# A change to a kernel

A Trainium2 kernel in Tile. Each change is traced through the code before it is run; then its result is given, and at the end why.

## The inputs

From the reference program:

~~~python
D_MODEL = 1024
BATCH = 1
SEQ = 1024
DEPTH = 1
CHUNK = 64
CONV_DIM = D_MODEL // 2
CONV_WIDTH = 31
N_HEADS = 8
HEAD_DIM = 64
ATT_DIM = N_HEADS * HEAD_DIM
QBLOCK = 128
D_FF = ((8 * D_MODEL + 3 * 256 - 1) // (3 * 256)) * 256
EPS = 1e-6
IN_COLS = 2 * CONV_DIM + 3 * ATT_DIM + 2 * D_MODEL
kernel_name = "hybrid_conformer_conv_stickbreaking_block"
_drawn_inputs = setup_inputs
def setup_inputs(seed: int = 0) -> dict:
    key = jax.random.key(seed)
    ks = jax.random.split(key, 20)
    f32 = jnp.float32
    def w(k, shape, fan_in):
        return jax.random.normal(k, shape, f32) * (fan_in ** -0.5)
    def gain(k, n):
        return 1.0 + 0.05 * jax.random.normal(k, (n,), f32)
    def bias(k, n):
        return 0.02 * jax.random.normal(k, (n,), f32)
    return {
        'x': jax.random.normal(ks[0], (BATCH, SEQ, D_MODEL), f32),
        'norm_mix_pre': gain(ks[1], D_MODEL),
        'w_in': w(ks[2], (D_MODEL, IN_COLS), D_MODEL),
        'conv_dw_w': w(ks[3], (CONV_WIDTH, CONV_DIM), CONV_WIDTH),
        'conv_dw_b': bias(ks[4], CONV_DIM),
        'conv_ln_g': gain(ks[5], CONV_DIM),
        'conv_ln_b': bias(ks[6], CONV_DIM),
        'w_conv_branch': w(ks[7], (CONV_DIM, D_MODEL), CONV_DIM),
        'b_conv_branch': bias(ks[8], D_MODEL),
        'w_att_branch': w(ks[9], (ATT_DIM, D_MODEL), ATT_DIM),
        'w_out': w(ks[10], (D_MODEL, D_MODEL), D_MODEL),
        'norm_mix_post': gain(ks[11], D_MODEL),
        'norm_ffn_pre': gain(ks[12], D_MODEL),
        'w_ffn_up': w(ks[13], (D_MODEL, 2 * D_FF), D_MODEL),
        'w_ffn_down': w(ks[14], (D_FF, D_MODEL), D_FF),
        'norm_ffn_post': gain(ks[15], D_MODEL),
    }
def setup_inputs(seed=0):
    import zlib
    import numpy as np
    out = dict(_drawn_inputs(seed))
    spreads = {}
    factors = {'conv_ln_b': 4.867, 'b_conv_branch': 3.19}
    for name, (base, spread) in spreads.items():
        noise = np.random.default_rng([zlib.crc32(name.encode()), seed]).standard_normal(out[name].shape)
        drawn = base * np.exp(spread * noise) if base else spread * noise
        out[name] = __import__('jax').numpy.asarray(drawn.astype(out[name].dtype))
    for name, factor in factors.items():
        out[name] = (out[name] * factor).astype(out[name].dtype)
    return out
~~~

## The kernel

This version passes the check below.

~~~python
from contextlib import ExitStack
import concourse.bass as bass
import concourse.tile as tile
from concourse import mybir
from concourse._compat import with_exitstack
F32 = mybir.dt.float32
F32R = mybir.dt.float32r
BF16 = mybir.dt.bfloat16
AF = mybir.ActivationFunctionType
ALU = mybir.AluOpType
PSUM = bass.MemoryType.PSUM
DRAM = bass.MemoryType.DRAM
P = 128
S = 1024
D = 1024
NT = S // P
NK = D // P
HALF = 512
CONV_W = 31
NCB = 4
NH = 8
NFB = 22
RBUFS = 6
ABUFS = 4
SGT = 6
EPS = 1e-6
MASKED = -1e30
QSCALE = 0.125
VG, VF, VLG, VLB, VDB, VBB = 0, 8, 16, 20, 24, 28
NVEC = 36
@with_exitstack
def layer_kernel(ctx, tc, x, vecs, dww, gains, ident_d, mask_d, wv, wi, wbr, wo, wu, wd, out):
    nc = tc.nc
    PE, V, A, G, SP = nc.tensor, nc.vector, nc.scalar, nc.gpsimd, nc.sync
    def pool(name, bufs=1, **kw):
        return tc.tile_pool(name=name, bufs=bufs, reuse_waits="tile", **kw)
    const = ctx.enter_context(pool("const"))
    big = ctx.enter_context(pool("big"))
    wst = ctx.enter_context(pool("wst"))
    work = ctx.enter_context(pool("work"))
    drp = ctx.enter_context(tc.tile_pool(name="drp", bufs=1, space=DRAM))
    x1d = drp.tile([S, D], F32, name="x1d")
    ident = const.tile([P, P], F32, name="ident")
    mask = const.tile([P, P], F32, name="mask")
    vec = const.tile([P, NVEC], F32, name="vec")
    dw = const.tile([P, NCB, CONV_W], F32, name="dw")
    mhalf = const.tile([P, 1], F32, name="mhalf")
    hH = big.tile([P, NK, S], F32R, name="hH")
    hL = big.tile([P, NK, S], F32R, name="hL")
    def load_w(src, pl=None, bufs=2, n=1024, sub=None):
        pl = pl or wst
        raw = wst.tile([P, 1024], F32, name="wraw", tag="wraw", bufs=2)[:, 0:n]
        SP.dma_start(out=raw, in_=src)
        wh = pl.tile([P, n], F32R, name="wh", tag="wh", bufs=bufs)
        wl = pl.tile([P, n], F32R, name="wl", tag="wl", bufs=bufs)
        A.activation(out=wh, in_=raw, func=AF.Copy)
        (sub or G).tensor_tensor(out=wl, in0=raw, in1=wh.bitcast(F32), op=ALU.subtract)
        return wh, wl
    def mm3(ps, steps, first=True, last=True):
        n = len(steps)
        for j, (lh, ll, rh, rl) in enumerate(steps):
            PE.matmul(ps, lhsT=lh, rhs=rh, start=(first and j == 0), stop=False)
            PE.matmul(ps, lhsT=lh, rhs=rl, start=False, stop=False)
        for j, (lh, ll, rh, rl) in enumerate(steps):
            PE.matmul(ps, lhsT=ll, rhs=rh, start=False, stop=(last and j == n - 1))
    def dense_T(w, c, ps, rhs=None, nk=NK):
        wh, wl = w
        cs = slice(c * HALF, (c + 1) * HALF)
        steps = []
        for k in range(nk):
            ws = slice(k * P, (k + 1) * P)
            rh, rl = (hH[:, k, cs], hL[:, k, cs]) if rhs is None else (rhs[k][0][:, cs], rhs[k][1][:, cs])
            steps.append((wh[:, ws], wl[:, ws], rh, rl))
        mm3(ps, steps)
    def w4(nm):
        return work.tile([P, S + 32], F32, name=nm, tag="w4", bufs=3)
    def small(nm, n=1):
        return work.tile([P, n], F32, name=nm, tag=f"sm{n}", bufs=8)
    def power_of(ssq, scale, n=1):
        v = small("pv", n)
        V.tensor_scalar(out=v, in0=ssq, scalar1=scale, scalar2=EPS, op0=ALU.mult, op1=ALU.add)
        r = small("pr", n)
        G.tensor_tensor(out=r, in0=v, in1=mhalf if n == 1 else mhalf.broadcast_to([P, n]), op=ALU.pow)
        return r
    def transpose_split(psp, tag, src, tb):
        for half in range(2):
            tp = psp.tile([P, 4, P], F32, name="tp", tag=tag)
            for kk in range(4):
                k = half * 4 + kk
                PE.transpose(out=tp[:, kk, :], in_=src[:, k * P:(k + 1) * P], identity=ident)
            dst = (slice(None), slice(half * 4, half * 4 + 4), slice(tb * P, (tb + 1) * P))
            A.activation(out=hH[dst], in_=tp, func=AF.Copy)
            V.tensor_tensor(out=hL[dst], in0=tp, in1=hH[dst].bitcast(F32), op=ALU.subtract)
    mix_ctx = ExitStack()
    arp = mix_ctx.enter_context(pool("arp"))
    att_ctx = ExitStack()
    psz = att_ctx.enter_context(pool("psz", 3, space=PSUM))
    pst = att_ctx.enter_context(pool("pst", 2, space=PSUM))
    psa = att_ctx.enter_context(pool("psa", 1, space=PSUM))
    psd = att_ctx.enter_context(pool("psd", 2, space=PSUM))
    vtp = att_ctx.enter_context(pool("vtp"))
    def v_block(ws, tb):
        ps = psd.tile([P, HALF], F32, name="psv", tag="d")
        steps = []
        for k in range(NK):
            wh, wl = ws[k // 4]
            c = slice((k % 4) * 256, (k % 4) * 256 + 256)
            steps.append((hH[:, k, tb * P:(tb + 1) * P], hL[:, k, tb * P:(tb + 1) * P], wh[:, c], wl[:, c]))
        n = len(steps)
        for j, (lh, ll, rh, rl) in enumerate(steps):
            PE.matmul(ps[:, 0:256], lhsT=lh, rhs=rh, start=(j == 0), stop=False)
            PE.matmul(ps[:, 0:256], lhsT=lh, rhs=rl, start=False, stop=False)
            PE.matmul(ps[:, 0:256], lhsT=ll, rhs=rh, start=False, stop=(j == n - 1))
        v = vtp.tile([P, 4, P], F32R, name="vt", tag="vt", bufs=8)
        src = ps[:, 0:256].rearrange("p (h d) -> p h d", d=64)
        A.activation(out=v[:, :, 0:64], in_=src, func=AF.Copy)
        V.tensor_tensor(out=v[:, :, 64:128], in0=src, in1=v[:, :, 0:64].bitcast(F32), op=ALU.subtract)
        return v
    vts = []
    with pool("prep") as pp:
        gpre = pp.tile([P, D], F32, name="gpre")
        wvt = []
        G.memset(mhalf, -0.5)
        xts = {}
        def pre(tb):
            xt = w4("xt")[:, 0:D]
            parts = [slice(0, HALF), slice(HALF, D)] if tb == 0 else [slice(0, D)]
            for cs in parts:
                SP.dma_start(out=xt[:, cs], in_=x[tb * P:(tb + 1) * P, cs])
            if tb == 0:
                SP.dma_start(out=ident, in_=ident_d)
                SP.dma_start(out=gpre, in_=gains[0:1, :].broadcast_to([P, D]))
            junk = pp.tile([P, D], BF16, name="junk", tag="junk", bufs=1)
            sst = small("sst", 2)
            for n, cs in enumerate(parts):
                A.activation(out=junk[:, cs], in_=xt[:, cs], func=AF.Square, accum_out=sst[:, n:n + 1])
            ssq = sst[:, 0:1]
            if tb == 0:
                ssq = small("ssq")
                V.tensor_tensor(out=ssq, in0=sst[:, 0:1], in1=sst[:, 1:2], op=ALU.add)
            r = power_of(ssq, 1.0 / D)
            for cs in parts:
                V.scalar_tensor_tensor(out=xt[:, cs], in0=xt[:, cs], scalar=r, in1=gpre[:, cs], op0=ALU.mult, op1=ALU.mult)
            xts[tb] = xt
        pre(0)
        for tb in range(NT):
            if tb == 0:
                wvt.append(load_w(wv[0, 0], pp, sub=V))
            if tb + 1 < NT:
                pre(tb + 1)
            transpose_split(psz, "z", xts[tb], tb)
            if tb == 0:
                wvt.append(load_w(wv[0, 1], pp, sub=V))
            else:
                vts.append(v_block(wvt, tb - 1))
        vts.append(v_block(wvt, NT - 1))
    SP.dma_start(out=mask, in_=mask_d)
    SP.dma_start(out=vec, in_=vecs)
    SP.dma_start(out=dw, in_=dww)
    ap_ = att_ctx.enter_context(pool("attp"))
    att_raw = [arp.tile([P, S], F32, name=f"ar{p}", tag="ar", bufs=4) for p in range(4)]
    qfix = []
    for n in range(2):
        q = ap_.tile([P, HALF + 4], F32, name=f"qf{n}", tag=f"qf{n}")
        G.memset(q[:, HALF:HALF + 1], 1.0)
        qfix.append(q)
    qturn = [0]
    def k_tiles():
        return [ap_.tile([P, S], F32R, name="kst", tag="kq", bufs=6) for _ in range(2)]
    def k_chunk(w, ks, c):
        cs = slice(c * HALF, (c + 1) * HALF)
        ps = psd.tile([P, HALF], F32, name="psk", tag="d")
        dense_T(w, c, ps)
        for par in range(2):
            t = ks[par]
            r = slice(par * 64, par * 64 + 64)
            o = slice(64 - par * 64, 128 - par * 64)
            A.activation(out=t[r, cs], in_=ps[r, :], func=AF.Copy)
            V.tensor_tensor(out=t[o, cs], in0=ps[r, :], in1=t[r, cs].bitcast(F32), op=ALU.subtract)
    def q_tiles():
        return [ap_.tile([P, S], F32R, name="qh", tag="kq", bufs=6) for _ in range(2)], ap_.tile([P, S], F32R, name="ql", tag="ql", bufs=2)
    def q_chunk(w, qs, c):
        cs = slice(c * HALF, (c + 1) * HALF)
        ps = psd.tile([P, HALF], F32, name="psq", tag="d")
        dense_T(w, c, ps)
        qh, ql = qs
        for par in range(2):
            th = qh[par]
            r = slice(par * 64, par * 64 + 64)
            o = slice(64 - par * 64, 128 - par * 64)
            A.activation(out=th[r, cs], in_=ps[r, :], func=AF.Copy, scale=QSCALE)
            SP.dma_start(out=th[o, cs].bitcast(F32), in_=th[r, cs].bitcast(F32))
            V.scalar_tensor_tensor(out=ql[r, cs], in0=ps[r, :], scalar=QSCALE, in1=th[r, cs].bitcast(F32), op0=ALU.mult, op1=ALU.subtract)
    def chunk(par, qk, i, c, n, diag, pad, carry):
        ks, (qhs, ql) = qk
        kst, qh = ks[par], qhs[par]
        r = slice(par * 64, par * 64 + 64)
        ts_ = slice(i * P, (i + 1) * P)
        nn = max(n, 256)
        z = psz.tile([P, HALF], F32, name="z", tag="z")
        cs = slice(c * HALF, c * HALF + nn)
        PE.matmul(z[:, 0:nn], lhsT=qh[:, ts_], rhs=kst[:, cs], start=True, stop=False)
        PE.matmul(z[:, 0:nn], lhsT=ql[r, ts_], rhs=kst[r, cs], start=False, stop=True)
        if diag:
            V.tensor_tensor(out=z[:, n - P:n], in0=z[:, n - P:n], in1=mask, op=ALU.add)
        sg = ap_.tile([P, HALF], F32, name="sg", tag="sg", bufs=3)
        q = qfix[qturn[0] % len(qfix)]
        qturn[0] += 1
        R = ap_.tile([P, HALF + 8], F32, name="R", tag="R", bufs=RBUFS)
        A.activation(out=q[:, 0:n], in_=z[:, 0:n], func=AF.Sigmoid, scale=-1.0)
        A.activation(out=sg[:, 0:n], in_=z[:, 0:n], func=AF.Sigmoid)
        if diag:
            d = q[:, 0:n][:, ::-1]
            V.tensor_tensor_scan(out=R[:, 3:3 + n][:, ::-1], data0=d, data1=d, initial=1.0, op0=ALU.mult, op1=ALU.bypass)
            G.memset(R[:, 3 + n:4 + n + pad], 0.0)
            V.tensor_tensor(out=R[:, 4:3 + n], in0=sg[:, 0:n - 1], in1=R[:, 4:3 + n], op=ALU.mult)
        else:
            d = q[:, 1:n + 1][:, ::-1]
            V.tensor_tensor_scan(out=R[:, 4:4 + n][:, ::-1], data0=d, data1=d, initial=carry, op0=ALU.mult, op1=ALU.bypass)
            G.tensor_tensor(out=R[:, 4:4 + n], in0=sg[:, 0:n], in1=R[:, 4:4 + n], op=ALU.mult)
        return R
    def rows_of(h, m, qk):
        rows = []
        for ii in range(2):
            i = 2 * m + ii
            n_all = (i + 1) * P
            pad = P if ii == 0 else 0
            if n_all > HALF:
                r1 = chunk(h % 2, qk, i, 1, n_all - HALF, True, pad, None)
                r0 = chunk(h % 2, qk, i, 0, HALF, False, 0, r1[:, 3:4])
                rows.append((r0, r1))
            else:
                rows.append((chunk(h % 2, qk, i, 0, n_all, True, pad, None), None))
        return rows
    pend = []
    avs = [None]
    def av_step(h, m, b, aH, aL, vt):
        if m % 2 == 0 and b == 0:
            avs[0] = psa.tile([P, HALF], F32, name="av", tag="av")
        av = avs[0][:, (m % 2) * 256:(m % 2) * 256 + 256]
        hh = h % 4
        for jj in range(2):
            j = 2 * b + jj
            PE.matmul(av, lhsT=vt[j][:, hh, :], rhs=aH[:, jj, :], start=(j == 0), stop=False)
            PE.matmul(av, lhsT=vt[j][:, hh, :], rhs=aL[:, jj, :], start=False, stop=(j == 2 * m + 1))
        if m % 2 == 1 and b == m:
            cs = slice((m // 2) * HALF, (m // 2 + 1) * HALF)
            o = slice((h % 2) * 64, (h % 2) * 64 + 64)
            tmp = ap_.tile([64, HALF], F32, name="avt", tag="avt", bufs=1)
            A.activation(out=tmp, in_=avs[0][64:128, :], func=AF.Copy)
            V.tensor_tensor(out=att_raw[h // 2][o, cs], in0=avs[0][0:64, :], in1=tmp, op=ALU.add)
    def drain(keep):
        while len(pend) > keep:
            av_step(*pend.pop(0))
    def weigh(h, m, rows, vt, mid=None):
        for b in range(m + 1):
            tp = pst.tile([P, 2, 2, P], F32, name="tpa", tag="tp")
            for jj in range(2):
                j = 2 * b + jj
                for ii in range(2):
                    src = rows[ii][j // 4]
                    o = 4 + (j % 4) * P
                    PE.transpose(out=tp[:, jj, ii, :], in_=src[:, o:o + P], identity=ident)
            aH = ap_.tile([P, 2, 256], F32R, name="aH", tag="aH", bufs=ABUFS)
            aL = ap_.tile([P, 2, 256], F32R, name="aL", tag="aL", bufs=ABUFS)
            tpf = tp.rearrange("p a b c -> p a (b c)")
            A.activation(out=aH, in_=tpf, func=AF.Copy)
            V.tensor_tensor(out=aL, in0=tpf, in1=aH.bitcast(F32), op=ALU.subtract)
            pend.append((h, m, b, aH, aL, vt))
            drain(1)
            if mid and b == 1:
                mid()
    fills = {}
    def at(idx, fn, *args):
        fills.setdefault(idx, []).append((fn, args))
    wts, pairs = {}, {}
    def load_pair(pr, what):
        wts[what] = load_w(wi[(12 if what == "k" else 8) + pr])
        if what == "k":
            pairs[pr] = ([ap_.tile([P, S], F32R, name="kst", tag=f"k{j}", bufs=1 + j) for j in range(2)], None)
        else:
            qh = [ap_.tile([P, S], F32R, name="qh", tag=f"q{j}", bufs=1 + j) for j in range(2)]
            pairs[pr] = (pairs[pr][0], (qh, ap_.tile([P, S], F32R, name="ql", tag="ql", bufs=2)))
    def pair_chunk(pr, what, c):
        (k_chunk if what == "k" else q_chunk)(wts[what], pairs[pr][what == "q"], c)
    def load_v2(kk):
        wts[f"v{kk}"] = load_w(wv[1, kk])
    def v2_block(tb):
        vts2.append(v_block([wts["v0"], wts["v1"]], tb))
    us = []
    def load_glu(cb, what):
        wts[what] = load_w(wi[{"g": 4, "a": 0, "t": 28}[what] + cb])
        if what == "g":
            u = w4("u")
            G.memset(u[:, 0:CONV_W - 1], 0.0)
            us.append(u)
    def glu_chunk(cb, what, c, bank):
        ps = bank("psg")
        dense_T(wts[what], c, ps)
        dst = us[cb][:, CONV_W - 1 + c * HALF:CONV_W - 1 + (c + 1) * HALF]
        if what == "g":
            A.activation(out=dst, in_=ps, func=AF.Sigmoid)
        else:
            V.tensor_tensor(out=dst, in0=ps, in1=dst, op=ALU.mult)
    def bank_d(nm):
        return psd.tile([P, HALF], F32, name=nm, tag="d")
    vts2 = []
    load_pair(0, "k")
    load_pair(0, "q")
    pair_chunk(0, "k", 0)
    pair_chunk(0, "q", 0)
    at(0, pair_chunk, 0, "k", 1)
    at(1, pair_chunk, 0, "q", 1)
    for pr, (l0, l1, c0, c1, c2, c3) in ((1, (2, 3, 4, 6, 8, 9)), (2, (10, 11, 12, 13, 14, 15)), (3, (19, 20, 21, 23, 24, 25))):
        at(l0, load_pair, pr, "k")
        at(l1, load_pair, pr, "q")
        at(c0, pair_chunk, pr, "k", 0)
        at(c1, pair_chunk, pr, "q", 0)
        at(c2, pair_chunk, pr, "k", 1)
        at(c3, pair_chunk, pr, "q", 1)
    at(15, load_v2, 0)
    at(16, load_v2, 1)
    at(17, drain, 0)
    for tb in range(NT):
        at(17 + (tb + 1) // 3, v2_block, tb)
    fills[19].sort(key=lambda f: f[0] is load_pair)
    at(25, load_glu, 0, "g")
    at(26, load_glu, 0, "a")
    at(26, glu_chunk, 0, "g", 0, bank_d)
    at(27, glu_chunk, 0, "g", 1, bank_d)
    at(28, load_glu, 1, "g")
    at(28, glu_chunk, 0, "a", 0, bank_d)
    at(29, glu_chunk, 0, "a", 1, bank_d)
    at(30, load_glu, 1, "a")
    at(30, glu_chunk, 1, "g", 0, bank_d)
    at(31, glu_chunk, 1, "g", 1, bank_d)
    at(32, load_glu, 0, "t")
    at(32, glu_chunk, 1, "a", 0, bank_d)
    prev = None
    for idx in range(4 * NH + 1):
        cur = None
        if idx < 4 * NH:
            h, m = idx // 4, idx % 4
            cur = (h, m, rows_of(h, m, pairs[h // 2]))
        for fn, args in fills.get(idx, []):
            fn(*args)
        if prev:
            mid = (lambda: glu_chunk(1, "a", 1, bank_d)) if cur is None else None
            weigh(*prev, vts if prev[0] < 4 else vts2, mid)
        prev = cur
    drain(0)
    att_ctx.close()
    ps8 = ctx.enter_context(pool("ps8", 8, space=PSUM))
    def bank(nm):
        return ps8.tile([P, HALF], F32, name=nm, tag="d")
    with pool("mix") as mp:
        ones = mp.tile([P, P], F32, name="ones")
        avg = mp.tile([P, P], F32, name="avg")
        G.memset(ones, 1.0)
        G.memset(avg, 1.0 / 512.0)
        attHL = []
        accs = []
        merged = []
        dwq = []
        csums = []
        def dw_ops(cb):
            acc = arp.tile([P, S], F32, name="acc", tag="ar", bufs=4)
            accs.append(acc)
            u = us[cb]
            def first():
                V.tensor_scalar(out=acc, in0=u[:, 0:S], scalar1=dw[:, cb, 0:1], scalar2=vec[:, VDB + cb:VDB + cb + 1], op0=ALU.mult, op1=ALU.add)
            def tap(kk):
                V.scalar_tensor_tensor(out=acc, in0=u[:, kk:kk + S], scalar=dw[:, cb, kk:kk + 1], in1=acc, op0=ALU.mult, op1=ALU.add)
            def total():
                if cb == 1:
                    csums.append(w4("csum")[:, 0:S])
                if cb in (1, 2):
                    G.tensor_tensor(out=csums[0], in0=accs[0] if cb == 1 else csums[0], in1=acc, op=ALU.add)
            dwq.append((first, ()))
            for kk in range(1, CONV_W):
                dwq.append((tap, (kk,)))
            dwq.append((total, ()))
        def pump(n):
            for _ in range(min(n, len(dwq))):
                fn, args = dwq.pop(0)
                fn(*args)
        def att_split(pr):
            th = mp.tile([P, S], F32R, name="attH", tag="hl", bufs=8)
            tl = mp.tile([P, S], F32R, name="attL", tag="hl", bufs=8)
            A.activation(out=th, in_=att_raw[pr], func=AF.Copy)
            V.tensor_tensor(out=tl, in0=att_raw[pr], in1=th.bitcast(F32), op=ALU.subtract)
            attHL.append((th, tl))
        branch = [(1, d) for d in range(NK)] + [(0, d) for d in range(NK)]
        bq = []
        def next_branch():
            if not bq:
                bq.append(load_w(wbr[branch[0]], mp, n=512))
                branch.pop(0)
            w = bq.pop(0)
            if branch:
                bq.append(load_w(wbr[branch[0]], mp, n=512))
                branch.pop(0)
            return w
        def gate_sig(w, c):
            pg = bank("pg")
            dense_T(w, c, pg)
            sgt = mp.tile([P, HALF], F32, name="sgt", tag="sgt", bufs=SGT)
            A.activation(out=sgt, in_=pg, func=AF.Sigmoid)
            return sgt
        order = [("t", 0), ("t", 1), ("g", 2), ("a", 2), ("t", 2), ("t", 3), ("g", 3), ("a", 3), ("t", 4), ("t", 5), ("t", 6), ("t", 7)] + [("c", d) for d in range(NK)]
        base = {"a": 0, "g": 4, "t": 28, "c": 20}
        wq = [wts["t"]]
        pos = [1]
        def next_w():
            w = wq.pop(0)
            if pos[0] < len(order):
                kind, j = order[pos[0]]
                if kind == "g":
                    load_glu(j, "g")
                    wq.append(wts["g"])
                else:
                    wq.append(load_w(wi[base[kind] + j]))
                pos[0] += 1
            return w
        for pr in range(4):
            att_split(pr)
            if pr == 0:
                dw_ops(0)
                pump(3)
            if pr == 1:
                dw_ops(1)
        for kind, j in order:
            if kind == "c":
                break
            w = next_w()
            if kind == "t":
                w2 = next_branch()
                mg = mp.tile([P, S], F32, name="mg", tag="mg", bufs=8)
                for c in range(2):
                    cs = slice(c * HALF, (c + 1) * HALF)
                    sgt = gate_sig(w, c)
                    pb = bank("pb")
                    dense_T(w2, c, pb, attHL, 4)
                    V.tensor_tensor(out=mg[:, cs], in0=pb, in1=sgt, op=ALU.mult)
                    pump(8)
                merged.append(mg)
            else:
                wts[kind] = w
                for c in range(2):
                    glu_chunk(j, kind, c, bank)
                    pump(4)
                if kind == "a":
                    dw_ops(j)
        pump(1000)
        csum = csums[0]
        def diagonal(s):
            dg = w4("dg")[:, 0:S]
            V.tensor_tensor(out=dg.rearrange("p (t q) -> p t q", q=P), in0=ident.unsqueeze(1).broadcast_to([P, NT, P]), in1=s.unsqueeze(2).broadcast_to([P, NT, P]), op=ALU.mult)
            return dg
        def spread(mat, dg):
            res = [bank("sp0"), bank("sp1")]
            for c in range(2):
                PE.matmul(res[c], lhsT=mat, rhs=dg[:, c * HALF:(c + 1) * HALF], start=True, stop=True)
            return res
        gates = [[] for _ in range(NK)]
        gw = [None]
        def gate_half(d, c):
            if c == 0:
                gw[0] = next_w()
            gates[d].append(gate_sig(gw[0], c))
        for c in range(2):
            cs = slice(c * HALF, (c + 1) * HALF)
            V.tensor_tensor(out=csum[:, cs], in0=csum[:, cs], in1=accs[3][:, cs], op=ALU.add)
        mean = spread(avg, csum)
        gate_half(0, 0)
        sqs = []
        for cb in range(NCB):
            for c in range(2):
                cs = slice(c * HALF, (c + 1) * HALF)
                V.tensor_tensor(out=accs[cb][:, cs], in0=accs[cb][:, cs], in1=mean[c], op=ALU.subtract)
            sq = w4("sq")[:, 0:S]
            A.activation(out=sq, in_=accs[cb], func=AF.Square)
            sqs.append(sq)
            if cb == 1:
                G.tensor_tensor(out=sqs[1], in0=sqs[0], in1=sqs[1], op=ALU.add)
        V.tensor_tensor(out=sqs[3], in0=sqs[2], in1=sqs[3], op=ALU.add)
        V.tensor_tensor(out=sqs[3], in0=sqs[1], in1=sqs[3], op=ALU.add)
        gate_half(0, 1)
        gate_half(1, 0)
        pv = bank("pv")
        for tb in range(NT):
            PE.matmul(pv[:, tb:tb + 1], lhsT=sqs[3][:, tb * P:(tb + 1) * P], rhs=avg[:, 0:1], start=True, stop=True)
        dgr = diagonal(power_of(pv[:, 0:NT], 1.0, NT))
        gate_half(1, 1)
        rs = spread(ones, dgr)
        yHL = []
        for cb in range(NCB):
            for c in range(2):
                cs = slice(c * HALF, (c + 1) * HALF)
                V.tensor_tensor(out=accs[cb][:, cs], in0=accs[cb][:, cs], in1=rs[c], op=ALU.mult)
            g_, b_ = vec[:, VLG + cb:VLG + cb + 1], vec[:, VLB + cb:VLB + cb + 1]
            sy = w4("sy")[:, 0:S]
            A.activation(out=sy, in_=accs[cb], func=AF.Sigmoid, scale=g_, bias=b_)
            A.activation(out=accs[cb], in_=accs[cb], func=AF.Identity, scale=g_, bias=b_)
            V.tensor_tensor(out=sy, in0=accs[cb], in1=sy, op=ALU.mult)
            th = mp.tile([P, S], F32R, name="yH", tag="hl", bufs=8)
            tl = mp.tile([P, S], F32R, name="yL", tag="hl", bufs=8)
            A.activation(out=th, in_=sy, func=AF.Copy)
            V.tensor_tensor(out=tl, in0=sy, in1=th.bitcast(F32), op=ALU.subtract)
            yHL.append((th, tl))
        def conv_out(d):
            w2 = next_branch()
            for c in range(2):
                cs = slice(c * HALF, (c + 1) * HALF)
                pb = bank("pb")
                dense_T(w2, c, pb, yHL, 4)
                sgt = gates[d][c]
                V.scalar_tensor_tensor(out=sgt, in0=pb, scalar=vec[:, VBB + d:VBB + d + 1], in1=sgt, op0=ALU.add, op1=ALU.mult)
                V.tensor_tensor(out=merged[d][:, cs], in0=merged[d][:, cs], in1=sgt, op=ALU.add)
        def merge_split(d):
            for c in range(2):
                cs = slice(c * HALF, (c + 1) * HALF)
                A.activation(out=hH[:, d, cs], in_=merged[d][:, cs], func=AF.Copy)
                V.tensor_tensor(out=hL[:, d, cs], in0=merged[d][:, cs], in1=hH[:, d, cs].bitcast(F32), op=ALU.subtract)
        wos = []
        ahead = SGT // 2
        for d in range(2, ahead):
            gate_half(d, 0)
            gate_half(d, 1)
        for d in range(NK):
            conv_out(d)
            if d + ahead < NK:
                gate_half(d + ahead, 0)
                gate_half(d + ahead, 1)
                if d + ahead == NK - 1:
                    for k in range(2):
                        wos.append(load_w(wo[k]))
                    for dd in range(d + 1):
                        merge_split(dd)
            else:
                merge_split(d)
    mix_ctx.close()
    wdp = ctx.enter_context(pool("wdp"))
    ffw = []
    def load_up(f, kind):
        ffw.append(load_w(wu[f + kind * NFB], wdp if f == 0 else wst))
    with pool("outp") as op_:
        gpost = op_.tile([P, D], F32, name="gpost")
        gffn = op_.tile([P, D], F32, name="gffn")
        def load_o(k):
            wos.append(load_w(wo[k], op_, bufs=6))
        def out_steps(tb, e, ds, pb):
            tsl, es = slice(tb * P, (tb + 1) * P), slice(e * HALF, (e + 1) * HALF)
            for d in ds:
                PE.matmul(pb, lhsT=hH[:, d, tsl], rhs=wos[d][0][:, es], start=(d == 0), stop=False)
                PE.matmul(pb, lhsT=hL[:, d, tsl], rhs=wos[d][0][:, es], start=False, stop=False)
                PE.matmul(pb, lhsT=hH[:, d, tsl], rhs=wos[d][1][:, es], start=False, stop=(d == NK - 1))
        pos_ = {}
        for k in range(2, NK):
            load_o(k)
        SP.dma_start(out=gpost, in_=gains[1:2, :].broadcast_to([P, D]))
        SP.dma_start(out=gffn, in_=gains[2:3, :].broadcast_to([P, D]))
        for tb in range(3):
            pos_[tb] = [bank("po"), bank("po")]
        for d in range(NK):
            for tb in range(3):
                for e in range(2):
                    out_steps(tb, e, [d], pos_[tb][e])
        normed = {}
        def post(tb):
            tsl = slice(tb * P, (tb + 1) * P)
            xt = op_.tile([P, D], F32, name="xr", tag="xr", bufs=3)
            SP.dma_start(out=xt, in_=x[tsl, :])
            sst = small("sst", 2)
            for e in range(2):
                junk = op_.tile([P, D], BF16, name="junk", tag="junk", bufs=1)
                A.activation(out=junk[:, 0:HALF], in_=pos_[tb][e], func=AF.Square, accum_out=sst[:, e:e + 1])
            ssq = small("ssq")
            V.tensor_tensor(out=ssq, in0=sst[:, 0:1], in1=sst[:, 1:2], op=ALU.add)
            r = power_of(ssq, 1.0 / D)
            x1 = w4("x1")[:, 0:D]
            for e in range(2):
                es = slice(e * HALF, (e + 1) * HALF)
                V.scalar_tensor_tensor(out=x1[:, es], in0=pos_[tb][e], scalar=r, in1=gpost[:, es], op0=ALU.mult, op1=ALU.mult)
            V.tensor_tensor(out=x1, in0=x1, in1=xt, op=ALU.add)
            SP.dma_start(out=x1d[tsl, :], in_=x1)
            junk = op_.tile([P, D], BF16, name="junk", tag="junk", bufs=1)
            ssq = small("ssq")
            A.activation(out=junk, in_=x1, func=AF.Square, accum_out=ssq)
            r2 = power_of(ssq, 1.0 / D)
            V.scalar_tensor_tensor(out=xt, in0=x1, scalar=r2, in1=gffn, op0=ALU.mult, op1=ALU.mult)
            normed[tb] = xt
        for tb in range(3):
            post(tb)
        for tb in range(3, NT):
            pos_[tb] = [bank("po"), bank("po")]
            for e in range(2):
                out_steps(tb, e, range(NK), pos_[tb][e])
            transpose_split(ps8, "d", normed[tb - 3], tb - 3)
            post(tb)
            if tb == 4:
                load_up(0, 0)
                load_up(0, 1)
        def up_mm(w, c):
            ps = bank("pf")
            dense_T(w, c, ps)
            return ps
        transpose_split(ps8, "d", normed[NT - 3], NT - 3)
        lead = [up_mm(ffw[0], 0), up_mm(ffw[1], 0)]
        for tb in range(NT - 2, NT):
            transpose_split(ps8, "d", normed[tb], tb)
    groups = [[0]] + [[f, f + 1] for f in range(1, NFB - 3, 2)] + [[NFB - 3, NFB - 2, NFB - 1]]
    with pool("ffn") as fp:
        gpo = fp.tile([P, D], F32, name="gpo")
        facc = [fp.tile([P, D], F32, name=f"facc{tb}") for tb in range(NT)]
        fact, fdn = {}, {}
        def up(f):
            wg, wup = ffw.pop(0), ffw.pop(0)
            aH = fp.tile([P, S], F32R, name="fH", tag="fH", bufs=3)
            aL = fp.tile([P, S], F32R, name="fL", tag="fL", bufs=3)
            for c in range(2):
                cs = slice(c * HALF, (c + 1) * HALF)
                if f == 0 and c == 0:
                    pg, pu = lead
                else:
                    pg = up_mm(wg, c)
                    if c == 1 and f + 1 < NFB:
                        load_up(f + 1, 0)
                    pu = up_mm(wup, c)
                sl = fp.tile([P, HALF], F32, name="sl", tag="sl", bufs=3)
                A.activation(out=sl, in_=pg, func=AF.Silu)
                V.tensor_tensor(out=sl, in0=pu, in1=sl, op=ALU.mult)
                A.activation(out=aH[:, cs], in_=sl, func=AF.Copy)
                V.tensor_tensor(out=aL[:, cs], in0=sl, in1=aH[:, cs].bitcast(F32), op=ALU.subtract)
            if f + 1 < NFB:
                load_up(f + 1, 1)
            fact[f] = (aH, aL)
        def load_down(f):
            fdn[f] = load_w(wd[f], fp, bufs=1) if f == NFB - 1 else load_w(wd[f], wdp)
        def down_part(tb, e, fs, grp, pb):
            tsl, es = slice(tb * P, (tb + 1) * P), slice(e * HALF, (e + 1) * HALF)
            mm3(pb, [(fact[f][0][:, tsl], fact[f][1][:, tsl], fdn[f][0][:, es], fdn[f][1][:, es]) for f in fs], first=fs[0] == grp[0], last=fs[-1] == grp[-1])
        def squares(tb):
            xt = w4("x1r")[:, 0:D]
            SP.dma_start(out=xt, in_=x1d[tb * P:(tb + 1) * P, :])
            sst = small("sst", 2)
            for e in range(2):
                es = slice(e * HALF, (e + 1) * HALF)
                junk = fp.tile([P, HALF], BF16, name="junk", tag="junk", bufs=1)
                A.activation(out=junk, in_=facc[tb][:, es], func=AF.Square, accum_out=sst[:, e:e + 1])
            ssq = small("ssq")
            V.tensor_tensor(out=ssq, in0=sst[:, 0:1], in1=sst[:, 1:2], op=ALU.add)
            return tb, xt, power_of(ssq, 1.0 / D)
        def finish(tb, xt, r):
            tsl = slice(tb * P, (tb + 1) * P)
            for e in range(2):
                es = slice(e * HALF, (e + 1) * HALF)
                V.scalar_tensor_tensor(out=facc[tb][:, es], in0=facc[tb][:, es], scalar=r, in1=gpo[:, es], op0=ALU.mult, op1=ALU.mult)
                (G if tb < NT - 2 or (e == 0 and tb == NT - 2) else V).tensor_tensor(out=facc[tb][:, es], in0=facc[tb][:, es], in1=xt[:, es], op=ALU.add)
                SP.dma_start(out=out[tsl, es], in_=facc[tb][:, es])
        def down(gi):
            grp = groups[gi]
            final = gi == len(groups) - 1
            lead_banks = {}
            done = []
            cells = [(tb, e) for tb in range(NT) for e in range(2)]
            if final:
                for cell in cells[:4]:
                    lead_banks[cell] = bank("pfd")
                    down_part(*cell, grp[:-1], grp, lead_banks[cell])
            for tb, e in cells:
                es = slice(e * HALF, (e + 1) * HALF)
                if (tb, e) in lead_banks:
                    pb = lead_banks[(tb, e)]
                    down_part(tb, e, grp[-1:], grp, pb)
                else:
                    pb = bank("pfd")
                    down_part(tb, e, grp, grp, pb)
                if gi == 0:
                    V.tensor_copy(out=facc[tb][:, es], in_=pb)
                else:
                    V.tensor_tensor(out=facc[tb][:, es], in0=pb, in1=facc[tb][:, es], op=ALU.add)
                if final and e == 1:
                    done.append(squares(tb))
                    if len(done) > 1:
                        finish(*done.pop(0))
            if final:
                finish(*done.pop(0))
        SP.dma_start(out=gpo, in_=gains[3:4, :].broadcast_to([P, D]))
        for gi, grp in enumerate(groups):
            for f in grp:
                up(f)
                if f == grp[0]:
                    if gi:
                        down(gi - 1)
                    for ff in grp:
                        load_down(ff)
        down(len(groups) - 1)
def kernel(**inputs):
    import numpy as np
    import concourse.bacc as bacc
    from concourse.bass_utils import run_bass_kernel_spmd
    g = {k: np.asarray(v) for k, v in inputs.items()}
    def blocks(w, n):
        kk = w.shape[0] // P
        return np.ascontiguousarray(w.reshape(kk, P, n, P).transpose(2, 1, 0, 3)).reshape(n, P, kk * P)
    def cols(v):
        return v.reshape(-1, P).T
    w_in = g["w_in"]
    vecs = np.concatenate([cols(g[n]) for n in ("norm_mix_pre", "norm_ffn_pre", "conv_ln_g", "conv_ln_b", "conv_dw_b", "b_conv_branch")], axis=1)
    dww = g["conv_dw_w"].T.reshape(NCB, P, CONV_W).transpose(1, 0, 2)
    gains = np.stack([g[n] for n in ("norm_mix_pre", "norm_mix_post", "norm_ffn_pre", "norm_ffn_post")])
    wv = w_in[:, 2048:2560].reshape(2, 4, P, 2, 256).transpose(3, 0, 2, 1, 4).reshape(2, 2, P, 1024)
    idx = np.arange(P)
    mask = np.where(idx[None, :] >= idx[:, None], MASKED, 0.0)
    arrays = {
        "x": g["x"].reshape(S, D),
        "vecs": vecs,
        "dww": dww,
        "gains": gains,
        "ident": np.eye(P, dtype=np.float32),
        "mask": mask.astype(np.float32),
        "wv": wv,
        "wi": blocks(w_in, 36),
        "wbr": np.stack([blocks(g["w_conv_branch"], 8), blocks(g["w_att_branch"], 8)]),
        "wo": g["w_out"].reshape(NK, P, D),
        "wu": blocks(g["w_ffn_up"], 2 * NFB),
        "wd": g["w_ffn_down"].reshape(NFB, P, D),
    }
    nc = bacc.Bacc("TRN2", target_bir_lowering=False, num_devices=1)
    in_map, args = {}, []
    for name, a in arrays.items():
        a = np.ascontiguousarray(a)
        in_map[f"in_{name}"] = a
        args.append(nc.dram_tensor(f"in_{name}", a.shape, mybir.dt.from_np(a.dtype), kind="ExternalInput").ap())
    args.append(nc.dram_tensor("out_0", (S, D), F32, kind="ExternalOutput").ap())
    with tile.TileContext(nc) as tc:
        layer_kernel(tc, *args)
    r = run_bass_kernel_spmd(nc, [in_map], core_ids=[0])
    return r.results[0]["out_0"].reshape(1, S, D)
~~~

## The check

Each version is built for the chip and then run in the instruction-level simulator with its race detector on. The run must end, and the outputs must be finite and agree with the reference within bounds. A version can fail by a data race, a semaphore race, a deadlock, NaN or inf, wrong values, a read of memory that it has not written, or a refusal by the build. The simulator fills memory that was never written with NaN and refuses most reads of bytes that still belong to an earlier tile. Tile gives a tile its slot at its first write; tiles of one tag take their slots in the order in which the code first writes them, while other ready work may be reordered; a deadlock over slots is found when the kernel is built.

## Change 1, to the kernel above

~~~diff
--- before.py
+++ after.py
@@ -26,6 +26,7 @@
 EPS = 1e-6
 MASKED = -1e30
 QSCALE = 0.125
+ROOT = 1.0 / 32.0
 VG, VF, VLG, VLB, VDB, VBB = 0, 8, 16, 20, 24, 28
 NVEC = 36
 @with_exitstack
@@ -76,9 +77,12 @@
         return work.tile([P, S + 32], F32, name=nm, tag="w4", bufs=3)
     def small(nm, n=1):
         return work.tile([P, n], F32, name=nm, tag=f"sm{n}", bufs=8)
-    def power_of(ssq, scale, n=1):
+    def power_of(ms, n=1, other=None):
         v = small("pv", n)
-        V.tensor_scalar(out=v, in0=ssq, scalar1=scale, scalar2=EPS, op0=ALU.mult, op1=ALU.add)
+        if other is None:
+            V.tensor_scalar(out=v, in0=ms, scalar1=EPS, scalar2=None, op0=ALU.add)
+        else:
+            V.tensor_scalar(out=v, in0=ms, scalar1=other, scalar2=EPS, op0=ALU.add, op1=ALU.add)
         r = small("pr", n)
         G.tensor_tensor(out=r, in0=v, in1=mhalf if n == 1 else mhalf.broadcast_to([P, n]), op=ALU.pow)
         return r
@@ -122,37 +126,39 @@
         wvt = []
         G.memset(mhalf, -0.5)
         xts = {}
-        def pre(tb):
-            xt = w4("xt")[:, 0:D]
-            parts = [slice(0, HALF), slice(HALF, D)] if tb == 0 else [slice(0, D)]
-            for cs in parts:
-                SP.dma_start(out=xt[:, cs], in_=x[tb * P:(tb + 1) * P, cs])
+        def parts_of(tb):
+            return [slice(0, HALF), slice(HALF, D)] if tb == 0 else [slice(0, D)]
+        def fetch(tb):
+            xts[tb] = w4("xt")[:, 0:D]
+            for cs in parts_of(tb):
+                SP.dma_start(out=xts[tb][:, cs], in_=x[tb * P:(tb + 1) * P, cs])
             if tb == 0:
                 SP.dma_start(out=ident, in_=ident_d)
                 SP.dma_start(out=gpre, in_=gains[0:1, :].broadcast_to([P, D]))
+        def pre(tb):
+            if tb > 1:
+                fetch(tb)
+            xt = xts[tb]
+            parts = parts_of(tb)
             junk = pp.tile([P, D], BF16, name="junk", tag="junk", bufs=1)
             sst = small("sst", 2)
             for n, cs in enumerate(parts):
-                A.activation(out=junk[:, cs], in_=xt[:, cs], func=AF.Square, accum_out=sst[:, n:n + 1])
-            ssq = sst[:, 0:1]
-            if tb == 0:
-                ssq = small("ssq")
-                V.tensor_tensor(out=ssq, in0=sst[:, 0:1], in1=sst[:, 1:2], op=ALU.add)
-            r = power_of(ssq, 1.0 / D)
+                A.activation(out=junk[:, cs], in_=xt[:, cs], func=AF.Square, scale=ROOT, accum_out=sst[:, n:n + 1])
+            r = power_of(sst[:, 0:1], 1, sst[:, 1:2] if tb == 0 else None)
             for cs in parts:
                 V.scalar_tensor_tensor(out=xt[:, cs], in0=xt[:, cs], scalar=r, in1=gpre[:, cs], op0=ALU.mult, op1=ALU.mult)
-            xts[tb] = xt
+        fetch(0)
         pre(0)
-        for tb in range(NT):
-            if tb == 0:
-                wvt.append(load_w(wv[0, 0], pp, sub=V))
+        fetch(1)
+        transpose_split(psz, "z", xts[0], 0)
+        wvt.append(load_w(wv[0, 0], pp, sub=V))
+        pre(1)
+        wvt.append(load_w(wv[0, 1], pp, sub=V))
+        for tb in range(1, NT):
             if tb + 1 < NT:
                 pre(tb + 1)
             transpose_split(psz, "z", xts[tb], tb)
-            if tb == 0:
-                wvt.append(load_w(wv[0, 1], pp, sub=V))
-            else:
-                vts.append(v_block(wvt, tb - 1))
+            vts.append(v_block(wvt, tb - 1))
         vts.append(v_block(wvt, NT - 1))
     SP.dma_start(out=mask, in_=mask_d)
     SP.dma_start(out=vec, in_=vecs)
@@ -490,7 +496,7 @@
         pv = bank("pv")
         for tb in range(NT):
             PE.matmul(pv[:, tb:tb + 1], lhsT=sqs[3][:, tb * P:(tb + 1) * P], rhs=avg[:, 0:1], start=True, stop=True)
-        dgr = diagonal(power_of(pv[:, 0:NT], 1.0, NT))
+        dgr = diagonal(power_of(pv[:, 0:NT], NT))
         gate_half(1, 1)
         rs = spread(ones, dgr)
         yHL = []
@@ -574,10 +580,8 @@
             sst = small("sst", 2)
             for e in range(2):
                 junk = op_.tile([P, D], BF16, name="junk", tag="junk", bufs=1)
-                A.activation(out=junk[:, 0:HALF], in_=pos_[tb][e], func=AF.Square, accum_out=sst[:, e:e + 1])
-            ssq = small("ssq")
-            V.tensor_tensor(out=ssq, in0=sst[:, 0:1], in1=sst[:, 1:2], op=ALU.add)
-            r = power_of(ssq, 1.0 / D)
+                A.activation(out=junk[:, 0:HALF], in_=pos_[tb][e], func=AF.Square, scale=ROOT, accum_out=sst[:, e:e + 1])
+            r = power_of(sst[:, 0:1], 1, sst[:, 1:2])
             x1 = w4("x1")[:, 0:D]
             for e in range(2):
                 es = slice(e * HALF, (e + 1) * HALF)
@@ -586,8 +590,8 @@
             SP.dma_start(out=x1d[tsl, :], in_=x1)
             junk = op_.tile([P, D], BF16, name="junk", tag="junk", bufs=1)
             ssq = small("ssq")
-            A.activation(out=junk, in_=x1, func=AF.Square, accum_out=ssq)
-            r2 = power_of(ssq, 1.0 / D)
+            A.activation(out=junk, in_=x1, func=AF.Square, scale=ROOT, accum_out=ssq)
+            r2 = power_of(ssq)
             V.scalar_tensor_tensor(out=xt, in0=x1, scalar=r2, in1=gffn, op0=ALU.mult, op1=ALU.mult)
             normed[tb] = xt
         for tb in range(3):
@@ -647,10 +651,10 @@
             for e in range(2):
                 es = slice(e * HALF, (e + 1) * HALF)
                 junk = fp.tile([P, HALF], BF16, name="junk", tag="junk", bufs=1)
-                A.activation(out=junk, in_=facc[tb][:, es], func=AF.Square, accum_out=sst[:, e:e + 1])
-            ssq = small("ssq")
-            V.tensor_tensor(out=ssq, in0=sst[:, 0:1], in1=sst[:, 1:2], op=ALU.add)
-            return tb, xt, power_of(ssq, 1.0 / D)
+                A.activation(out=junk, in_=facc[tb][:, es], func=AF.Square, scale=ROOT, accum_out=sst[:, e:e + 1])
+            return tb, xt, sst
+        def root(tb, xt, sst):
+            return tb, xt, power_of(sst[:, 0:1], 1, sst[:, 1:2])
         def finish(tb, xt, r):
             tsl = slice(tb * P, (tb + 1) * P)
             for e in range(2):
@@ -662,7 +666,7 @@
             grp = groups[gi]
             final = gi == len(groups) - 1
             lead_banks = {}
-            done = []
+            squared, rooted = [], []
             cells = [(tb, e) for tb in range(NT) for e in range(2)]
             if final:
                 for cell in cells[:4]:
@@ -681,11 +685,14 @@
                 else:
                     V.tensor_tensor(out=facc[tb][:, es], in0=pb, in1=facc[tb][:, es], op=ALU.add)
                 if final and e == 1:
-                    done.append(squares(tb))
-                    if len(done) > 1:
-                        finish(*done.pop(0))
+                    squared.append(squares(tb))
+                if final and (e == 0 or tb == NT - 1):
+                    if rooted:
+                        finish(*rooted.pop(0))
+                    if squared:
+                        rooted.append(root(*squared.pop(0)))
             if final:
-                finish(*done.pop(0))
+                finish(*rooted.pop(0))
         SP.dma_start(out=gpo, in_=gains[3:4, :].broadcast_to([P, D]))
         for gi, grp in enumerate(groups):
             for f in grp:
@@ -734,7 +741,7 @@
         in_map[f"in_{name}"] = a
         args.append(nc.dram_tensor(f"in_{name}", a.shape, mybir.dt.from_np(a.dtype), kind="ExternalInput").ap())
     args.append(nc.dram_tensor("out_0", (S, D), F32, kind="ExternalOutput").ap())
-    with tile.TileContext(nc) as tc:
+    with tile.TileContext(nc, linearize=True) as tc:
         layer_kernel(tc, *args)
     r = run_bass_kernel_spmd(nc, [in_map], core_ids=[0])
     return r.results[0]["out_0"].reshape(1, S, D)
~~~

### Trace

1. The diff, hunk by hunk.
- `ROOT = 1.0 / 32.0` is added.
- `power_of` loses its scale and gains `other`, a pointer scalar; tags `sm1`, `sm8`.
- `pre` is split into `fetch` and `pre`; Square gets `scale=ROOT`; the `ssq` add goes; trips 0 and 1 are unrolled; tags `w4`, `sm2`, `wraw`, `wh`, `wl`, `z`.
- The layer-norm call becomes `power_of(pv[:, 0:NT], NT)`.
- `post`: scale ROOT, add removed, two calls changed.
- `squares` returns `sst`; new `root`.
- `down`: `done` becomes `squared` and `rooted`; `finish` moves later; tags `w4`, `sm1`, `sm2`.
- `TileContext(nc, linearize=True)`.

2. Arithmetic. The Trainium skill, "ScalarE: Activation LUTs", states that an activation computes func(scale·in + bias). Square then gives x²/1024, and the accumulator gives Σx²/1024 with D = 1024, the old mean. The scale is a power of two, so no rounding is added. Every Square feeding an RMS norm carries the scale: `pre`, both in `post`, and `squares`. The layer-norm `sq` has no scale, and its 1/512 still comes from `avg`; the old scale there was 1.0, so dropping it changes nothing.

3. Argument positions. `power_of(pv[:, 0:NT], NT)` binds n = 8, other = None, so v = pv + EPS on [128, 8]. `power_of(ssq)` binds n = 1. `power_of(sst[:, 0:1], 1, sst[:, 1:2])` gives (sst0 + sst1) + EPS, the sum of both half means.

4. Operand legality. `scalar1=other` is an fp32 [128, 1] SBUF column starting at partition 0, like in0, so no quadrant mismatch arises; `scalar2=EPS` is an immediate. The Trainium skill, "DVE: scalar operands, raw-bit mode, write accounting and state across instructions", describes pointer scalars and fp32 immediates, and binds the shared-dtype rule to two pointers only. The one-op form reads one PSUM input on VectorE, which has a PSUM port; the GpSimd pow reads `v` in SBUF. The builder's signature for `scalar2=None` without `op1` is not printed.

5. Is `sst[:, 1:2]` read unwritten? In `pre`, it is passed only `if tb == 0`, where `parts_of(0)` has two halves and n = 0, 1 write both columns. For tb = 1..7 only column 0 is written and only column 0 is read. `post` and `squares` write both through `for e in range(2)`.

6. Who fills `xts[tb]`? `fetch(0)` precedes `pre(0)`, `fetch(1)` precedes `pre(1)`, and `if tb > 1: fetch(tb)` covers 2..7 through `pre(tb + 1)` for tb = 1..6. `ident` and `gpre` are loaded in `fetch(0)`, ahead of `pre(0)` and the first transpose. `G.memset(mhalf, -0.5)` still stands first. Transposes: 0 outside the loop, 1..7 inside. `v_block`: 0..6 inside, 7 after; `vts` has eight entries in order, and `wvt[0]`, `wvt[1]` are both loaded before `v_block(wvt, 0)`.

7. Slots of `w4` (three) in prep. Order: xt0, xt1, transpose 0 (last read of xt0), xt2 in trip 1, transpose 1, xt3 in trip 2. xt3 needs xt0's slot, freed earlier in program order. Trip 6 writes xt7 after transposes 0..5, with xt6 alone live. At most two are live. `wraw`, `wh`, `wl` take two tiles each on two slots. The neighbours on ScalarE at the start are Square(0) twice, the two `hH` copies of tb 0, the `wh` copy, Square(1): each depends only on earlier lines.

8. The final `down`, run by hand (the list logic after each cell).
- (0,0): both lists empty.
- (0,1): squares(0).
- (1,0): root(0).
- (1,1): squares(1).
- (2,0): finish(0), root(1).
- (2,1): squares(2).
- (4,0): finish(2), root(3).
- (6,1): squares(6).
- (7,0): finish(5), root(6).
- (7,1): squares(7), then since `tb == NT - 1`, finish(6), root(7).
- After the loop: `finish(*rooted.pop(0))` is finish(7).

All eight blocks finish once and `rooted` is not empty at the last pop. `squares(tb)` follows the adds of both halves of `facc[tb]`, and `finish` follows `root`, so `r` is written before its read.

9. Does the longer life of `x1r` overrun three `w4` slots? x1r(0) is written at (0,1) and last read at (2,0). x1r(1) at (1,1), x1r(2) at (2,1) after finish(0). x1r(3) at (3,1) needs a slot with only x1r(2) live, finish(1) having run at (3,0). At (7,1), x1r(7) joins x1r(6), x1r(5) being finished at (7,0). Two live at most. `sm2` holds one `sst` from squares to root; `sm1` holds `pv` and `pr` per block, with `pr` read two cells later, at most four of eight slots.

10. Removed instructions. The `ssq` adds carried the dependency from the ScalarE accumulator writes to VectorE. The new `tensor_scalar` reads the same two columns, one as in0 and one as `scalar1`, both access patterns of the tile `sst`; Tile derives the waits from them. No hand-written semaphore exists in the kernel, so none goes missing.

11. `linearize=True`. The implementation is not printed and the Trainium skill does not say. The question the code can answer is whether strict program order holds a slot wait on a later line.
- `kq` tags are unused; `k0` has one slot. `load_pair(1,"k")` at idx 2 only names the tile; its first write is `pair_chunk(1,"k",0)` at idx 4, after head 0's last `rows_of` at idx 3. `q0` is written at idx 6. `k1`, `q1`, `ql` have two slots.
- Pair 2: `k0` is written at idx 12, after head 2's rows at idx 8..11. `k1` reuses pair 0's slot, last read at idx 7. Pair 3: `k0` at 21, after head 4 ends at 19.
- `vt` (eight): `drain 0` at 17 follows weigh of idx 15 at idx 16, then `v2_block` writes.
- `R` (six): idx 3 writes four while idx 2's four are pending? Idx 2 has i = 4, 5 and idx 3 has i = 6, 7, four tiles each, eight against six, with `weigh(prev)` after `rows_of(cur)`.

12. That count, followed. At idx 3 the third new R, the seventh live, is written by the VectorE scan in `chunk`, and needs a slot freed by the PE transposes in `weigh(h, 2)`, which stand later in the code. Allocation order at idx 2: r1(i4), r0(i4), r1(i5), r0(i5). At idx 2's start, idx 1's two are live, total six, fitting. At idx 3, two free slots take r1(i6), r0(i6); r1(i7) waits. Transposes b = 0, 1 read r0 tiles, b = 2 reads r1 tiles. On PE, all eight z matmuls of idx 3 stand ahead; the fourth z needs a `z` slot (three), freed by sigmoids of the first, which is available. The sigmoid into `q` for chunk 4 waits on scan 2, fine. b = 0, 1 use both `tp` slots and free r0(i4), r0(i5) only if any slot serves; `reuse_waits="tile"` semantics are not printed. Before b = 1, `drain(1)` after b = 0 leaves one pending, so PE reaches b = 1 without VectorE; the fill at idx 3 is `load_pair`, off PE and VectorE. With oldest-slot reuse, r1(i4) needs b = 2, whose `tp` slot needs the VectorE `aL` of b = 0, behind the blocked scan. At idx 15, `pair_chunk(2,"q",1)` is one `psd` bank, not blocking PE. A cycle is possible only under strict order with rotating slots.

13. Weighing. Values, coverage and the changed slot lives close. The riskiest new access is `sst[:, 1:2]`, closed by `if tb == 0 else None`. The open point is step 12: in plain program order the seventh R write precedes the line that frees any slot, so a linear order with no moving ahead of `weigh` cannot assign it. Idx 3 meets this on the first head. Forecast: a slot deadlock found at build.

Verdict before the run: it deadlocks (chance of passing: 42 in 100).

### Result

The version deadlocked.

~~~text
DeadlockException: Deadlock detected!
Tile R_838 (needed by I-841, InstTensorScalarPtr from kernel.py::220) is waiting for a slot of tag 'R' (without tag= or offset=, a tile's tag is its name) of pool 'attp' (bufs=6); all of that tag's slots are held by R_743, R_753, R_763, R_773, R_818, R_828.
If the tiles on a line above must be live at the same time, raise bufs= for their tag or give some of them another tag.
  line 744, in kernel: with tile.TileContext(nc, linearize=True) as tc:
~~~

## Trying a fix

Steps 11 to 13 found it. The six holders match idx 2's four tiles, R_743 to R_773, plus idx 3's R_818 and R_828; R_838 is the seventh. Strict order needs eight at `RBUFS`; `ABUFS` must pay for the space.

~~~diff
--- before.py
+++ after.py
@@ -21,6 +21,6 @@
 NH = 8
 NFB = 22
-RBUFS = 6
-ABUFS = 4
+RBUFS = 8
+ABUFS = 3
 SGT = 6
 EPS = 1e-6
~~~

Rows of one idx take at most four `R` tiles, and `weigh` of the previous idx follows, so eight slots suffice. Two more cost 4160 bytes per partition; one fewer `aH` and `aL` returns 4096. The attention phase counts about 212096 bytes against about 208 KiB. `drain(1)` keeps at most two `aH`/`aL` pairs live, within three. The other tags recount as safe in program order; the build's exact space limit and an unseen effect of the linear order remain. Chance of passing: 83 in 100.

The patched version passed the check.

The run confirms that eight `R` and three `aH`/`aL` slots build and agree with the reference under `linearize=True`; the patched version was not run on a chip. The patch cures the fault and keeps the change whole; it gives up the fourth slot of `aH` and of `aL`. "`ABUFS` must pay" is too strong: cutting `sg` from three slots to one frees the same 4096 bytes. The byte totals remain a hand count.

## Why change 1 failed

A slot returns only after its tile's last use, so under a linear order each tag needs as many slots as it has tiles live at once in code order. The rule comes from the slot allocation and from the message, which lists all slots as held. Before the change the same loop stood in the passing kernel with the same six slots. What protected it was the scheduler's freedom to move ready work ahead: likely the first transposes of `weigh`, which free the two `r0` tiles.

On a chip. The build stops while the instructions are being ordered, so no program exists and nothing reaches a chip.

The trace in hindsight. Step 13 decided it, on the count of steps 11 and 12. Step 12 is false in "possible only under strict order with rotating slots": in a linear order `weigh` stands wholly after `rows_of`, so the choice of slot does not matter; step 13 dropped the condition. Step 9's "`pr` read two cells later" fails for block 6, rooted at (7,0) and finished at (7,1), one cell later, and for block 7, rooted at (7,1) and finished right after the loop. Step 1's "trips 0 and 1 are unrolled" is false too: the new loop is `for tb in range(1, NT)`, so only trip 0 is unrolled. Steps 11 to 13 rested on the unprinted `linearize`, step 12 on `reuse_waits`, step 4 on the `scalar2=None` signature. The message settles the first doubt. The patched version, which keeps every hunk of the change, `linearize=True` included, settles the signature. No second fault showed.

To carry over. When a change alters the scheduling option of `TileContext`, count for every tag, unchanged code included, the tiles live in plain code order against `bufs`. A loop that writes the next trip's tiles before the previous trip's last readers can fit only through reordering when the tiles of both trips that are live at once in code order outnumber `bufs`.
